# A change to a kernel

A Trainium2 kernel in raw Bass. Each change is traced through the code before it is run; then its result is given, and at the end why.

## The inputs

From the reference program:

~~~python
D_MODEL = 1024
BATCH = 1
SEQ = 256
DEPTH = 2
N_MIXERS = 2
N_POOL_GROUPS = 4
POOL_GROUP = D_MODEL // N_POOL_GROUPS
POOL_WINDOWS = (2, 4, 8, 16)
N_HEADS = 16
QK_NOPE = 64
QK_ROPE = 32
V_HEAD = 64
Q_LORA = D_MODEL // 4
KV_LORA = D_MODEL // 8
ROPE_THETA = 10000.0
D_FF = 11 * D_MODEL // 4
Q_BLOCK = 128
EPS = 1e-6
N_MOD = 9
N_POOL_LAYERS = (DEPTH + 1) // 2
N_MLA_LAYERS = DEPTH // 2
ATTN_SCALE = (QK_NOPE + QK_ROPE) ** -0.5
DEPTH_2 = 1
CONV_DIM = 512
CONV_WIDTH = 3
NSA_HEADS = 8
NSA_KV_GROUPS = 2
NSA_HPG = NSA_HEADS // NSA_KV_GROUPS
NSA_HEAD_DIM = 64
NSA_DIM = NSA_HEADS * NSA_HEAD_DIM
CMP_LEN = 32
CMP_STRIDE = 16
CMP_HIDDEN = 256
SLC_LEN = 64
SLC_TOPN = 8
SLC_FORCE_BONUS = 1e6
WINDOW = 512
NSA_QBLOCK = 64
GDN_HEADS = 4
GDN_HEAD_DIM = 128
GDN_DIM = GDN_HEADS * GDN_HEAD_DIM
GDN_CONV = 4
GDN_CHUNK = 64
N_BRANCH = 3
BRANCH_DIM = 512
D_IN = 3 * CONV_DIM + NSA_DIM + 6 * NSA_KV_GROUPS * NSA_HEAD_DIM + 3 * NSA_HEADS + 4 * GDN_DIM + 2 * GDN_HEADS
def setup_inputs(seed=0):
    out = dict(first_inputs(seed))
    for name, value in second_inputs(seed + 1).items():
        if name != "x":
            out[name + "_2"] = value
    return out
def setup_inputs(seed=0):
    import zlib
    import numpy as np
    out = dict(_drawn_inputs(seed))
    spreads = {}
    factors = {'pool_b': 3.349,
     'mla_q_norm': 4.126,
     'norm_mix_2': 5.455,
     'nsa_qk_gain_2': 57.127,
     'cmp_pe_2': 64.0,
     'gdn_a_log_2': 3.159,
     'gdn_out_gain_2': 64.0,
     'b_gate_2': 24.499,
     'norm_ffn_2': 19.041,
     'b_router_group_2': 26.766,
     'b_router_expert_2': 57.524,
     'cmp_w1_2': 3.42,
     'cmp_w2_2': 3.11}
    for name, (base, spread) in spreads.items():
        noise = np.random.default_rng([zlib.crc32(name.encode()), seed]).standard_normal(out[name].shape)
        drawn = base * np.exp(spread * noise) if base else spread * noise
        out[name] = __import__('jax').numpy.asarray(drawn.astype(out[name].dtype))
    for name, factor in factors.items():
        out[name] = (out[name] * factor).astype(out[name].dtype)
    return out
~~~

## The kernel

This version passes the check below. Parts that the changes do not touch are left out, as marked.

~~~python
from contextlib import ExitStack
import concourse.bass as bass
from concourse import mybir
F32 = mybir.dt.float32
F32R = mybir.dt.float32r
ALU = mybir.AluOpType
ACT = mybir.ActivationFunctionType
AX = mybir.AxisListType
P = 128
S = 256
D = 1024
KT = D // P
TT = S // P
SLOT = KT * P
CHUNK = 3 * SLOT
RING = 6
EPS = 1e-6
DEPTH = 2
NF = 2816 // P
# ... lines 20 to 22 left out
NCMP = 15
# ... lines 24 to 33 left out
BASE = {}
# ... lines 35 to 38 left out
    BASE[_n] = _at
# ... lines 40 to 52 left out
def build(nc, stream, cols_d, ident_d, x_d, masks_d, out_d):
    ctx = ExitStack()
    with ctx:
        def sb(name, shape):
            return ctx.enter_context(nc.sbuf_tensor(name, shape, F32))
        names = {}
        def sem(name):
            if name not in names:
                names[name] = ctx.enter_context(nc.semaphore(name))
            return names[name]
        ring = sb("ring", [P, RING, CHUNK])
        X = sb("X", [P, KT, S])
        h_at = nc.sbuf_base
        H = sb("H", [P, KT, S])
# ... lines 67 to 73 left out
        modC = sb("modC", [P, DEPTH, 3, KT])
        silc = sb("silc", [P, KT])
        rstd = sb("rstd", [P, S])
        act = sb("act", [P, 2, S])
        sg = sb("sg", [P, 2, S])
        eps = sb("eps", [P, 1])
        st = sb("st", [P, 512])
        psA = ctx.enter_context(nc.psum_tensor("psA", [P, 4, 512], F32))
        psG = ctx.enter_context(nc.psum_tensor("psG", [P, 2, 512], F32))
        psS = ctx.enter_context(nc.psum_tensor("psS", [P, 2, 512], F32))
        ident, ones, before = cst[:, 0:P], cst[:, P:2 * P], cst[:, 2 * P:3 * P]
# ... lines 85 to 93 left out
        def chunk(n, a=0, b=CHUNK):
            return ring[:, n % RING, a:b]
        Y, SQ = tiles(0, 2), tiles(2, 2)
# ... lines 97 to 104 left out
        WG = [part(4 + 4 * b, 4).rearrange("p (h n) -> p h n", h=2) for b in range(2)]
        WD = [part(12 + 2 * b, 2).rearrange("p (h n) -> p h n", h=2) for b in range(3)]
        HP = part(18, 4).rearrange("p (h k s) -> p h k s", h=2, k=KT)
# ... lines 108 to 110 left out
        chunk_used, h_ready, x_ready = sem("chunk_used"), sem("h_ready"), sem("x_ready")
        full = [sem(f"chunk_full{j}") for j in range(RING)]
        def arrived(eng, n, i=0):
            if isinstance(i, int):
                eng.wait_ge(full[(n + i) % RING], 16 * ((n + i) // RING + 1))
            else:
                eng.wait_ge(full[n % RING], i * 16 // RING + 16 * (n // RING + 1))
        def take_over(eng, stage):
            arrived(eng, BASE[stage] - 1 + RING)
        class Chain:
            def __init__(self, eng, name):
                self.eng, self.name, self.n = eng, name, {}
            def link(self, ins, name=None):
                name = name or self.name
# ... lines 125 to 130 stand in the diff
                return (lambda k: modA[:, i, s, k:k + 1]), (lambda k: mod[:, i, 24 * s + k:24 * s + k + 1])
            name = "norm_mix" if n == 6 else "norm_ffn"
            return (lambda k: col(name, k)), None
        block = ctx.enter_context(nc.Block())
        @block.sync
        def _(sp):
            sp.dma_start(cols[:, :], cols_d).then_inc(sem("cols_in"), 16)
            sp.dma_start(cst[:, :], ident_d).then_inc(sem("cst_in"), 16)
            for j in range(RING):
                sp.dma_start(ring[:, j, :], stream[j, :, :]).then_inc(full[j], 16)
                if j == 2:
                    sp.dma_start(X[:, :, :], x_d).then_inc(sem("x_in"), 16)
            whole = NCHUNK // RING * RING
            with sp.Fori(1, NCHUNK // RING) as r:
                i = r * RING
                for j in range(RING):
                    sp.wait_ge(chunk_used, i + (j + 1 - RING))
                    sp.dma_start(ring[:, j, :], stream[bass.ds(i + j, 1), :, :].rearrange("o p n -> (o p) n")).then_inc(full[j], 16)
            for n in range(whole, NCHUNK):
                sp.wait_ge(chunk_used, n + 1 - RING)
                sp.dma_start(ring[:, n % RING, :], stream[n, :, :]).then_inc(full[n % RING], 16)
            sp.wait_ge(x_ready, 4 * 9)
            sp.dma_start(out_d, X[:, :, :]).then_inc(sem("out_written"), 16)
# ... lines 154 to 174 left out
        GT = st[:, 0:64].rearrange("p (t c) -> p t c", t=TT)
        GATE = st[:, 64:64 + 48].rearrange("p (t c) -> p t c", t=TT)
        NMAX = st[:, 120:124].rearrange("p (b t) -> p b t", b=2)
        SUM = st[:, 124:128].rearrange("p (b t) -> p b t", b=2)
        FAC = st[:, 128:132].rearrange("p (b t) -> p b t", b=2)
        BETA, GG, GC, EGC, KD, BG, GX = (st[:, 136 + 8 * i:144 + 8 * i] for i in range(7))
# ... lines 181 to 186 stand in the diff
        def unit_col(t, h, n):
            return t[:, n * GH + h:n * GH + h + 1]
        def per_unit(t, n):
            return t[:, n * GH:(n + 1) * GH][:, :, None].to_broadcast([P, GH, P])
# ... lines 191 to 267 left out
        def _(pe):
            def mm(out, lhsT, rhs, start, stop):
                return nc.tensor.matmul(out, lhsT, rhs, start=start, stop=stop, skip_group_check=True)
# ... lines 271 to 279 left out
            def first_ada(j):
# ... lines 281 to 288 left out
                last.then_inc(chunk_used, 1)
            def turn_ada(wide):
                pe.wait_ge(sem("ada_row"), 1 if wide else 2)
                m0, n, per, at = (0, 12, 4, 0) if wide else (12, 6, 2, 512)
                for m in range(n):
                    i, o = m // per, at + (m % per) * P
# ... lines 295 to 312 stand in the diff
                    pe.wait_ge(sem("lo_gu"), i + (t + 1))
                    if t >= 2:
                        pe.wait_ge(sem("act_ready"), i + (t - 1))
                    for u in range(2):
                        out = psG[:, t % 2, u * S:(u + 1) * S]
# ... lines 318 to 325 stand in the diff
                                              stop=(g == h == 0 and k == KT - 1))
                    last.then_inc(sem("gu_ready"), 1)
                def down(i, f, first=False, final=False):
                    t = t0 + f
                    pe.wait_ge(sem("lo_dn"), i + (t + 1))
                    pe.wait_ge(sem("act_ready"), i + (t + 1))
                    for m in range(KT):
                        for g, h in ((1, 0), (0, 1), (0, 0)):
                            last = mm(psA[:, m // 2, (m % 2) * S:(m % 2 + 1) * S],
# ... lines 335 to 341 stand in the diff
                if na:
                    with pe.Fori(0, na // RING) as g:
                        i = g * RING
# ... lines 345 to 359 left out
            def pool():
# ... lines 361 to 371 left out
                last.then_inc(chunk_used, 1)
            def mla():
# ... lines 374 to 471 left out
                for u in range(HEADS):
                    j = (u + 3) // 2
                    if u % 2 == 1 and j < HEADS // 2:
                        pe.wait_ge(sem("mla_kvout"), 8)
                        pe.wait_ge(sem("mla_q"), j)
                        if j in (2, 6):
                            pe.sem_inc(chunk_used, 1)
# ... lines 479 to 486 left out
                pe.sem_inc(chunk_used, 1)
                for m in range(KT):
# ... lines 489 to 494 left out
                    if s == 2 or m == KT - 1:
                        last.then_inc(chunk_used, 1)
            def hybrid():
                c = BASE["hyb"]
                take_over(pe, "hyb")
                def g_step(name, ins):
                    ins.then_inc(sem("gdn_pe"), 1)
# ... lines 502 to 507 left out
                def fill(s):
# ... lines 509 to 544 left out
                    if chunk_ends(s):
                        pe.sem_inc(chunk_used, 1)
# ... lines 547 to 553 left out
                def spread(out, rows, n, t):
                    return mm(out, ident[0:n, t:t + 1].to_broadcast([n, P]), rows, start=True, stop=True)
                arrived(pe, c)
                for t in range(TT):
                    for k in range(KT):
                        pe.wait_ge(h_ready, 8 * 6 + k + 1)
                        last = mm(psS[:, 1, t * 32:(t + 1) * 32], H[:, k, t * P:(t + 1) * P],
                                  chunk(c, k * 32, k * 32 + 32), start=(k == 0), stop=(k == KT - 1))
                g_step("small", last)
                fill(0)
                fill(1)
                fill(2)
                pe.wait_ge(sem("msk_in"), 16)
# ... lines 567 to 822 left out
                for m in range(KT):
# ... lines 824 to 829 left out
                    if s == 2:
                        last.then_inc(chunk_used, 1)
                last.then_inc(sem("hyb_acc"), 1)
            def router():
                c = BASE["out"] + 2
                for t in range(TT):
                    for k in range(KT):
                        pe.wait_ge(h_ready, 8 * 7 + k + 1)
                        a = 2 * SLOT + k * 36
                        last = mm(psS[:, 1, t * 36:(t + 1) * 36], H[:, k, t * P:(t + 1) * P],
                                  chunk(c, a, a + 36), start=(k == 0), stop=(k == KT - 1))
                last.then_inc(chunk_used, 1)
                for t in range(TT):
                    for k in range(KT):
                        last = nc.tensor.transpose(psA[:, 2 * t + k // 4, (k % 4) * P:(k % 4 + 1) * P],
                                                   H[:, k, t * P:(t + 1) * P], ident)
# ... lines 846 to 849 left out
                mm(psS[:, 0, E:2 * E], ones, ASG[:, 0, :], start=False, stop=True).then_inc(sem("rt_cnt"), 1)
                pe.wait_ge(sem("rt_max1"), 1)
                nc.tensor.transpose(psS[0:1, 0, 256:256 + P], blk(22)[:, 128:129], ident).then_inc(sem("rt_max1t"), 1)
# ... lines 853 to 855 left out
            def sparse():
# ... lines 857 to 870 left out
                def gate_up(r, p):
                    pe.wait_ge(sem("sp_xe"), r * 6 + 2 * (p + 1))
                    c = c0 + 8 * p
                    for u in range(2):
                        for k in range(KT):
                            for e in range(2):
                                g = (u * KT + k) * 2 + e
                                if g % 6 == 0:
                                    arrived(pe, c + g // 6, r * 24)
                                last = mm(psS[64 * e:64 * e + 64, u, :], XE[:, k, e * CAP:(e + 1) * CAP],
                                          half(c, g), start=(k == 0), stop=(k == KT - 1))
                                if g % 6 == 5:
                                    last.then_inc(chunk_used, 1)
                    last.then_inc(sem("sp_gu"), 1)
# ... lines 885 to 889 left out
                def down(r, p):
                    pe.wait_ge(sem("sp_htout"), r * 3 + (p + 1))
                    c = c0 + 8 * p
                    for h in range(2):
                        if p < NP - 1 or not isinstance(r, int):
                            pe.wait_ge(sem("sp_xe"), r * 6 + (2 * (p + 1) + h + 1))
                        for f in range(FE):
                            for e in range(2):
# ... lines 898 to 902 left out
                                if g % 6 == 5:
                                    last.then_inc(chunk_used, 1)
# ... lines 905 to 941 left out
                scatter(0, NP - 1, final=True).then_inc(sem("moe_acc"), 1)
            def dense():
                c0, t0 = BASE["moe"], 4 * NF
# ... lines 945 to 958 left out
                def step(r, p):
# ... lines 960 to 962 left out
                    for j in range(8):
                        e, f = divmod(j, FE)
                        pe.wait_ge(sem("act_ready"), r * 24 + (n + j - 1))
# ... lines 966 to 970 left out
                        last.then_inc(sem("gu_ready"), 1)
                    pe.wait_ge(sem("act_ready"), r * 24 + (n + 8))
                    pe.sem_inc(chunk_used, 5)
                    for h in range(2):
                        for f in range(FE):
                            for e in range(2):
# ... lines 977 to 979 left out
                                for m in range(4 * h, 4 * h + 4):
                                    first = isinstance(r, int) and p == 0 and e == f == 0 and m % 2 == 0
# ... lines 982 to 984 left out
                                if g % 6 == 5:
                                    last.then_inc(chunk_used, 1)
# ... lines 987 to 990 left out
                pe.wait_ge(chunk_used, NCHUNK)
                pe.sem_inc(sem("moe_acc"), 1)
            pe.sem_inc(sem("down_done"), 1)
            pe.wait_ge(sem("silc_ready"), 1)
# ... lines 995 to 1004 stand in the diff
            pre_norm(1)
            pool()
            post_norm(1)
            pre_norm(2)
            ffn(NF, NF, 1, ADA[2], 4)
            post_norm(2)
# ... lines 1011 to 1031 left out
        def _(ac):
            A = nc.scalar.activation
            ch = Chain(ac, "act_step")
            def root(dst, ps, scale):
                A(dst, ps, ACT.Sqrt, bias=eps[:, 0:1], scale=scale).then_inc(sem("root_ready"), 1)
            def weight_parts(i, j, c, t, f):
                arrived(ac, c, j)
                if f >= 2:
# ... lines 1040 to 1073 stand in the diff
                    ac.wait_ge(sem("act_ready"), i + (t - 1))
                A(sg[:, t % 2, :], psG[:, t % 2, 0:S], ACT.Silu).then_inc(sem("silu_ready"), 1)
            def ffn(c0, t0, nf, na=0):
                def one(i, f):
                    silu(i, t0 + f)
                    ac.wait_ge(sem("hidden"), i + (t0 + f + 1))
                    A(AP[:, f % 2, 0, :], act[:, f % 2, :], ACT.Copy).then_inc(sem("hidden_hi"), 1)
# ... lines 1081 to 1095 left out
            def mla():
                ac.wait_ge(sem("mla_lat"), 1)
                A(LSQ[:, 0, :], psA[:, 0, 0:S], ACT.Square).then_inc(sem("mla_sq"), 1)
                ac.wait_ge(sem("mla_lat"), 2)
                A(KR, psA[:, 1, 0:S], ACT.Copy).then_inc(sem("mla_sq"), 1)
# ... lines 1101 to 1107 left out
                A(LSQ[:, 2, :], psA[:, 3, 0:S], ACT.Square).then_inc(sem("mla_sq"), 1)
# ... lines 1109 to 1111 left out
                for b in range(4):
                    ac.wait_ge(sem("mla_kv"), b + 1)
                    A(KH[0:64, 4 * b:4 * b + 4:2, :], psA[0:64, b, :].rearrange("p (a s) -> p a s", a=2),
                      ACT.Copy).then_inc(sem("mla_kvout"), 1)
# ... lines 1116 to 1120 left out
                def soft(h):
# ... lines 1122 to 1124 left out
                    for t in range(TT):
                        A(PB[:, h % 4, t * S:(t + 1) * S], psA[:, h % 4, t * S:(t + 1) * S], ACT.Exp,
                          bias=NMAX[:, h % 2, t:t + 1],
# ... lines 1128 to 1134 left out
                for u in range(HEADS):
# ... lines 1136 to 1140 left out
                    A(PTB[:, u % 4, :], psG[:, u % 2, :], ACT.Copy).then_inc(sem("mla_pt"), 1)
                    if (u % 2 == 0 and u) or u == HEADS - 1:
                        p = (u + 1) // 2 - 1 if u == HEADS - 1 else u // 2 - 1
                        ac.wait_ge(sem("mla_pv"), p + 1)
                        A(MO[:, p, :], psS[:, 1, 0:S], ACT.Copy).then_inc(sem("mla_o"), 1)
            def hybrid():
                def g_step(name, ins):
                    ins.then_inc(sem("gdn_act"), 1)
# ... lines 1149 to 1152 left out
                def high(s):
                    c, a = slot_at(s)
                    arrived(ac, c)
                    A(WS[s % 3][:, 0, :], chunk(c, a, a + SLOT), ACT.Copy).then_inc(sem("slot_hi"), 1)
# ... lines 1157 to 1162 left out
                def tick(s):
# ... lines 1164 to 1169 left out
                    if s in (5, 11):
                        dst, src = UK[:, s // 3 - 1:s // 3 + 1, :], pair(s)
                        A(dst[0:64], src[0:64], ACT.Copy)
                        A(dst[64:P, :, 0:S - 1], src[64:P, :, 1:S], ACT.Copy).then_inc(sem("u_act"), 1)
                    elif s in (17, 19):
                        A(UZ[:, s - 17:s - 15, :], pair(s), ACT.Silu).then_inc(sem("u_act"), 1)
                    elif s in (33, 35):
                        A(UQ[:, s - 33:s - 31, :], pair(s), ACT.Copy).then_inc(sem("u_act"), 1)
                    elif s in (37, 39):
                        A(UKV[:, s - 37:s - 35, :], pair(s), ACT.Copy).then_inc(sem("u_act"), 1)
# ... lines 1180 to 1182 left out
                    elif s in (24, 26, 30, 32):
                        t = (24, 26, 30, 32).index(s)
                        ac.wait_ge(sem("ya_ready"), t + 1)
                        A(BM[0][0][:, t, :], CY, ACT.Copy).then_inc(sem("branch_hi"), 1)
# ... lines 1187 to 1190 left out
                for s in range(3):
                    high(s)
                for k in range(KT):
                    ac.wait_ge(h_ready, 8 * 6 + k + 1)
                    A(HY[:, 0, k, :], H[:, k, :], ACT.Copy).then_inc(sem("hy_hi"), 1)
                after("gdn_pe", GP, "small")
                g_step("gt", A(GT, psS[:, 1, 0:64].rearrange("p (t c) -> p t c", t=2), ACT.Copy))
                after("gdn_act", GA, "gt")
                A(GATE, GT[:, :, 0:24], ACT.Sigmoid)
                g_step("sig", A(BETA.rearrange("p (t h) -> p t h", t=2), GT[:, :, 24:28], ACT.Sigmoid))
                after("gdn_dve", GD, "z")
                A(AL, col("a_log", 0, 4), ACT.Exp)
                ch.link(A(EGC, GX, ACT.Abs))
                ch.link(A(EGC, EGC, ACT.Exp, scale=-1.0))
                g_step("ln", A(EGC, EGC, ACT.Ln, bias=ones[:, 0:1]))
# ... lines 1206 to 1237 left out
                for lev in range(1, 7):
                    for y in range(2):
                        ac.wait_ge(sem("gdn_p1"), 2 * lev - 1 + y)
                        A(blk(16)[:, 512 * y:512 * y + 512], psA[:, y, :], ACT.Copy).then_inc(sem("gdn_p1out"), 1)
# ... lines 1242 to 1284 left out
                A(BM[2][0], YG, ACT.Copy).then_inc(sem("branch_hi"), 1)
# ... lines 1286 to 1299 left out
                def copy(p):
# ... lines 1301 to 1304 left out
                    rows, w = (NCMP, S) if y == 0 else (P, 384)
                    A(NPTB[p % 2][0:rows, 0:768].rearrange("p (g s) -> p g s", g=2)[:, :, 0:w],
                      psS[0:rows, 0:2, 0:w], ACT.Copy).then_inc(sem("nsa_pt"), 1)
                def outcome(t):
                    ac.wait_ge(sem("nsa_pv"), 3 * t + 3)
                    A(BM[1][0][:, t, :], psG[:, 1, 0:S], ACT.Copy).then_inc(sem("branch_hi"), 1)
# ... lines 1311 to 1326 left out
            def router():
                ac.wait_ge(sem("rt_htok"), 1)
                A(HTOK.rearrange("p t (b n) -> p (t b) n", b=2), psA[:, :, :], ACT.Copy).then_inc(sem("htok_out"), 1)
# ... lines 1330 to 1332 left out
            def sparse():
                for b in range(NP // 2):
                    ac.wait_ge(sem("sp_gtps"), b + 1)
                    A(SELGT[:, b * 512:(b + 1) * 512], psG[:, b % 2, :], ACT.Copy).then_inc(sem("sp_gt"), 1)
                with ac.Fori(0, NP) as p:
# ... lines 1338 to 1340 left out
                    A(HT.rearrange("p f s -> p (f s)"), psS[:, 0, :], ACT.Copy).then_inc(sem("sp_htout"), 1)
            def dense():
                for j in range(NP):
                    ac.wait_ge(sem("dn_ps"), j + 1)
                    A(GB[:, j * 512:(j + 1) * 512], psG[:, j % 2, :], ACT.Copy).then_inc(sem("dn_bc"), 1)
                with ac.Fori(0, E * FE, 2) as i:
                    silu(i, 4 * NF)
                    silu(i, 4 * NF + 1)
            ac.wait_ge(sem("cols_in"), 16)
# ... lines 1350 to 1371 stand in the diff
            router()
            ac.wait_ge(sem("rt_flag"), 1)
            n = ac.value_load(most[0:1, 0:1], min_val=0, max_val=S)
# ... lines 1375 to 1380 left out
        def _(ve):
# ... lines 1382 to 1384 left out
            def ada(g0, c, j, g=0):
# ... lines 1386 to 1400 left out
                ve.sem_inc(chunk_used, 1)
            def weight_parts(i, c, t, f):
                ve.wait_ge(sem("hi_gu"), i + (t + 1))
                V.tensor_tensor(WG[f % 2][:, 1, :], chunk(c, 0, 2 * SLOT), WG[f % 2][:, 0, :],
                                ALU.subtract).then_inc(sem("lo_gu"), 1)
                ve.wait_ge(sem("hi_dn"), i + (t + 1))
                V.tensor_tensor(WD[f % 3][:, 1, :], chunk(c, 2 * SLOT, CHUNK), WD[f % 3][:, 0, :],
                                ALU.subtract).then_inc(sem("lo_dn"), 1)
                ve.wait_ge(sem("lo_gu"), i + (t + 1))
                ve.wait_ge(sem("lo_dn"), i + (t + 1))
                ve.sem_inc(chunk_used, 1)
            def mod_out(layer, a, n):
                link(V.tensor_tensor(mod[:, layer, a:a + n], psS[:, 1, 0:n],
                                     col("ada_b", 72 * layer + a, n), ALU.add))
                for s in range(3):
                    for q, out in ((1, modA), (2, modC)):
                        end = 24 * s + 8 * q + 8
                        if a < end <= a + n:
                            link(V.scalar_tensor_tensor(out[:, layer, s, :], mod[:, layer, end - 8:end], 1.0,
                                                        col("norm_g", 48 * layer + 16 * s + 8 * (q - 1), 8),
                                                        ALU.add, ALU.mult))
                            if q == 2 and s != 1:
                                link(V.tensor_scalar(out[:, layer, s, :], out[:, layer, s, :], 0.5, None, ALU.mult))
            roots = Chain(ve, "root_used")
            def root(dst):
# ... lines 1426 to 1467 stand in the diff
                    if b < 3:
                        scaled(b + 1)
                    ve.wait_ge(sem("y_scaled"), 4 * n + b + 1)
                    V.tensor_tensor(X[:, 2 * b:2 * b + 2, :], X[:, 2 * b:2 * b + 2, :], Y[:, 2 * b:2 * b + 2, :],
                                    ALU.add).then_inc(x_ready, 1)
                ve.wait_ge(x_ready, 4 * n + 8)
            def ffn(c0, t0, nf, na=0, g0=0):
                def hidden(i, f):
                    ve.wait_ge(sem("silu_ready"), i + (t0 + f + 1))
                    V.tensor_tensor(act[:, f % 2, :], sg[:, f % 2, :], psG[:, f % 2, S:2 * S],
                                    ALU.mult).then_inc(sem("hidden"), 1)
                def low(i, f):
                    ve.wait_ge(sem("hidden_hi"), i + (t0 + f + 1))
                    V.tensor_tensor(AP[:, f % 2, 1, :], act[:, f % 2, :], AP[:, f % 2, 0, :],
                                    ALU.subtract).then_inc(sem("act_ready"), 1)
# ... lines 1483 to 1502 left out
            def sparse():
# ... lines 1504 to 1522 left out
                def ys(p):
                    ve.wait_ge(sem("sp_dn"), p + 1)
                    V.tensor_copy(YS[:, 0:512], psG[:, 0, :]).then_inc(sem("sp_ys"), 1)
                    ve.wait_ge(chunk_used, p * 8 + (BASE["moe"] + 8))
                    V.tensor_copy(YS[:, 512:1024], psG[:, 1, :]).then_inc(sem("sp_ys"), 1)
# ... lines 1528 to 1534 left out
            def dense():
# ... lines 1536 to 1538 left out
                with ve.Fori(0, NP) as p:
                    for j in range(8):
# ... lines 1541 to 1546 left out
                        V.tensor_tensor(HD[:, j, :], sg[:, t % 2, :], psG[:, t % 2, S:2 * S],
                                        ALU.mult).then_inc(sem("act_ready"), 1)
# ... lines 1549 to 1576 left out
                        last.then_inc(sem("y_ready"), 1)
# ... lines 1578 to 1580 left out
            def mla():
# ... lines 1582 to 1606 left out
                def largest(h):
                    ve.wait_ge(sem("mla_score"), h + 1)
                    negate_max(psA[:, h % 4, :].rearrange("p (t s) -> p t s", t=2), h, "mla_max")
                def scaled(h):
                    ve.wait_ge(sem("mla_exp"), 2 * h + 2)
                    link(V.reciprocal(FAC[:, h % 2, :], SUM[:, h % 2, :]))
                    for t in range(TT):
                        last = V.tensor_scalar(PB[:, h % 4, t * S:(t + 1) * S], PB[:, h % 4, t * S:(t + 1) * S],
                                               FAC[:, h % 2, t:t + 1], None, ALU.mult)
                    last.then_inc(sem("mla_p"), 1)
# ... lines 1617 to 1626 left out
            def hybrid():
                def g_step(name, ins, wait=True):
                    ins.then_inc(sem("gdn_dve"), 1)
                    if wait:
                        ve.wait_ge(sem("gdn_dve"), GD[name])
# ... lines 1632 to 1845 left out
                V.tensor_tensor(BM[2][1], YG, BM[2][0], ALU.subtract).then_inc(sem("branch_lo"), 1)
# ... lines 1847 to 1855 left out
                def largest(p):
                    t, y = PAIRS[p]
                    ve.wait_ge(sem("nsa_score"), p + 1)
                    if p >= 2:
                        ve.wait_ge(sem("nsa_tr"), p - 1)
                    buf, top = NPB[p % 2], TP[p % 2]
                    for g in range(2):
                        slope = 2.0 ** (-(g * 4 + t + 1))
                        x, w = buf[:, 384 * g:384 * g + 384], (2 * NCMP if y == 0 else 384)
                        nd = MK[:, M_OK + 2:M_OK + 2 + w] if y == 0 else MK[:, M_ND:M_ND + w]
                        link(V.scalar_tensor_tensor(x[:, 0:w], nd, slope, psA[:, 2 * (p % 2) + g, 0:w],
                                                    ALU.mult, ALU.add))
                        if y == 0:
                            last = V.tensor_reduce(top[:, 2 * g:2 * g + 2],
                                                   x[:, 0:w].rearrange("p (t s) -> p t s", t=2), AX.X, ALU.max)
                        else:
                            V.tensor_reduce(top[:, 2 * g + 1:2 * g + 2], x[:, 0:S], AX.X, ALU.max)
                            last = V.tensor_reduce(top[:, 2 * g:2 * g + 1], x[:, S:384], AX.X, ALU.max)
                    link(last)
                    link(V.tensor_scalar(NM[p % 2], top, -1.0, None, ALU.mult), "nsa_max")
                def scaled(p):
                    t, y = PAIRS[p]
                    ve.wait_ge(sem("nsa_exp"), p + 1)
                    f = FC[p % 2]
                    link(V.reciprocal(f, SM[p % 2]))
                    gate = GATE[:, :, y * 8 + t:y * 8 + t + 5:4].rearrange("p i g -> p g i")
                    f3 = f.rearrange("p (g i) -> p g i", g=2)
                    link(V.tensor_tensor(f3, f3, gate, ALU.mult))
                    for g in range(2):
                        for i in range(TT):
                            a, w = (i * NCMP, NCMP) if y == 0 else ((0, S) if i else (S, P))
                            x = NPB[p % 2][:, 384 * g + a:384 * g + a + w]
                            last = V.tensor_scalar(x, x, f[:, 2 * g + i:2 * g + i + 1], None, ALU.mult)
                    link(last, "nsa_p")
                def outcome_low(t):
                    ve.wait_ge(sem("branch_hi"), 6 + t)
                    V.tensor_tensor(BM[1][1][:, t, :], psG[:, 1, 0:S], BM[1][0][:, t, :], ALU.subtract)\
# ... lines 1893 to 1903 stand in the diff
                outcome_low(3)
                for s in range(71, NFILL):
                    tick(s)
# ... lines 1907 to 1912 left out
            def router():
# ... lines 1914 to 1926 left out
                Z = w[:, 640:656].rearrange("p (i t o) -> p i t o", i=8, t=2)
                for i in range(32):
                    V.memset(W32[:, i:i + 1], float(32 - i))
                for i in range(4):
                    V.memset(W4[:, i:i + 1], float(4 - i))
                ve.wait_ge(chunk_used, BASE["out"] + 3)
                rt = psS[:, 1, 0:72].rearrange("p (t c) -> p t c", t=2)
                b36 = col("b_rt", 0, 36)[:, None, :].to_broadcast([P, 2, 36])
                link(V.tensor_tensor(LGT, rt, b36, ALU.add))
                def first_max(src, weights, out, best, n):
                    link(V.tensor_reduce(Z[:, best], src, AX.X, ALU.max))
                    link(V.tensor_tensor(out, src, Z[:, best].to_broadcast([P, 2, n]), ALU.is_equal))
                    link(V.tensor_tensor(out, out, weights[:, None, :].to_broadcast([P, 2, n]), ALU.mult))
                    link(V.tensor_reduce(Z[:, 7], out, AX.X, ALU.max))
                    link(V.tensor_tensor(out, out, Z[:, 7].to_broadcast([P, 2, n]), ALU.is_equal))
# ... lines 1942 to 1973 left out
            V.memset(eps[:, :], EPS)
            ve.wait_ge(sem("cols_in"), 16)
            link(V.memset(st[:, :], 0.0))
            V.memset(ONE8[:, 7:8], 1.0)
            V.memset(HALVES[0:64, 10:11], 1.0)
# ... lines 1979 to 1985 stand in the diff
            ffn(BASE["ffn0"], 0, NF, ADA[1], 1)
            ve.wait_ge(sem("ada_sum"), 8)
            mod_out(0, 18, 54)
            post_norm(0, (sem("down_done"), NF + 1), 0, 0)
# ... lines 1990 to 1996 stand in the diff
            mod_out(1, 0, 54)
            post_norm(2, (sem("down_done"), 2 * NF + 1), 0, 2)
            pre_norm(3, 2)
            ffn(BASE["ffn2"], 2 * NF, NF, ADA[3], 7)
            ve.wait_ge(sem("ada_sum"), 16)
            mod_out(1, 54, 18)
            post_norm(3, (sem("down_done"), 3 * NF + 1), 1, 0)
# ... lines 2004 to 2008 left out
            post_norm(5, (sem("down_done"), 4 * NF + 1), 1, 2)
# ... lines 2010 to 2021 left out
        def _(po):
            po.wait_ge(sem("gdn_act"), GA["gt"])
# ... lines 2024 to 2071 left out
        both = up.transpose(3, 1, 2, 0, 4).reshape(NF, P, 2 * SLOT)
# ... lines 2073 to 2094 left out
    both = np.concatenate([np.concatenate([plain] + rope), np.concatenate(rope + [plain])], axis=1) * MLA_SCALE
# ... lines 2096 to 2214 left out
~~~

## The check

Each version is built for the chip and then run in the instruction-level simulator with its race detector on. The run must end, and the outputs must be finite and agree with the reference within bounds. A version can fail by a data race, a semaphore race, a deadlock, NaN or inf, wrong values, a read of memory that it has not written, or a refusal by the build. The simulator fills memory that was never written with NaN and refuses most reads of bytes that still belong to an earlier tile. The race detector takes semaphore waits and drains, with what follows from them, as order. Queue order serves between TensorE's matmuls and transposes, except in the row-tile case below; on another engine it does not order a compute instruction's write after an earlier compute instruction's read, whatever the distance. It also counts as data races, when nothing orders them, two engines on one PSUM bank and 32-partition quadrant, reads included; two matmuls from different row tiles of one tiling mode into one bank and quadrant; and two Pool instructions in which different Q7 cores both read or both write the same 16 partitions, the cores being counted from each operand's start partition. A wait on an engine's compute instruction covers its earlier compute instructions. Most reads of SBUF or PSUM bytes last written under another tensor's name are refused, padding included.

## Change 1, to the kernel above

~~~diff
--- before.py
+++ after.py
@@ -125,6 +125,10 @@
                 self.n[name] = self.n.get(name, 0) + 1
                 ins.then_inc(sem(name), 1)
                 self.eng.wait_ge(sem(name), self.n[name])
+        def norm_at(n, post):
+            return 2 * n + 1 if post else min(2 * n, n + 6)
+        def norm_rows(post):
+            return psS[:, 0 if post else 1, S:2 * S]
         def pre_cols(n):
             if n < 6:
                 i, s = divmod(n, 3)
@@ -181,6 +185,7 @@
         AL = st[:, 200:204]
         TOP = st[:, 216:220].rearrange("p (b t) -> p b t", b=2)
         RL = st[:, 208:216]
+        RC = st[:, 400:464]
         ONE8, HALVES = st[:, 224:239], st[:, 240:262]
         NM, SM, FC, TP = ([st[:, a + 4 * b:a + 4 * b + 4] for b in range(2)] for a in (264, 272, 280, 288))
         RKC, KCSQ = st[:, 300:300 + 2 * NCMP], st[:, 332:332 + 2 * NCMP]
@@ -295,18 +300,35 @@
                     last = mm(psS[:, 1, m0 + m:m0 + m + 1], ADR[0:96, o:o + P], ident[0:96, 32 * i:32 * i + 1],
                               start=True, stop=True)
                 last.then_inc(sem("ada_sum"), 1)
-            def pre_norm(n):
+            def squares(k, post, first, final):
+                for g in range(4):
+                    last = mm(psS[32 * g:32 * g + 32, 0 if post else 1, 0:64], ones[:, 0:32],
+                              SQ[:, k, 64 * g:64 * g + 64], start=first, stop=final)
+                return last
+            def spread(n, post):
+                pe.wait_ge(sem("norm_inv"), norm_at(n, post) + 1)
+                for g in range(4):
+                    last = mm(norm_rows(post)[:, 64 * g:64 * g + 64], ident[:, 32 * g:32 * g + 1].to_broadcast([P, P]),
+                              RC, start=(g == 0), stop=True)
+                last.then_inc(sem("norm_row"), 1)
+            def pre_sums(n):
                 for k in range(KT):
                     if k % 2 == 0:
                         pe.wait_ge(sem("pre_sq"), 4 * n + k // 2 + 1)
-                    last = mm(psS[:, 0, 0:S], ones, SQ[:, k, :], start=(k == 0), stop=(k == KT - 1))
+                    last = squares(k, False, k == 0, k == KT - 1)
                 last.then_inc(sem("pre_sum"), 1)
+            def pre_norm(n):
+                pre_sums(n)
+                spread(n, False)
             def post_norm(n):
-                for k in range(KT):
-                    if k % 2 == 0:
-                        pe.wait_ge(sem("post_sq"), 4 * n + k // 2 + 1)
-                    last = mm(psS[:, 0, 0:S], ones, SQ[:, k, :], start=(k == 0), stop=(k == KT - 1))
+                for i, k in enumerate((0, 1, 2, 3, 4, 5, 6, 7) if n == 1 else (0, 1, 2, 3, 6, 7, 4, 5)):
+                    if n != 1 and k == 6:
+                        pe.wait_ge(sem("post_sq_ve"), n - (n > 1) + 1)
+                    elif k % 2 == 0:
+                        pe.wait_ge(sem("post_sq"), 3 * n + (n > 1) + k // 2 + 1)
+                    last = squares(k, True, i == 0, i == KT - 1)
                 last.then_inc(sem("post_sum"), 1)
+                spread(n, True)
             def ffn(t0, nf, layer, na=0, g0=0):
                 def gate_up(i, f):
                     t = t0 + f
@@ -318,8 +340,6 @@
                         w = WG[f % 2][:, :, u * SLOT:(u + 1) * SLOT]
                         for terms in (((1, 0), (0, 1)), ((0, 0),)):
                             for k in range(KT):
-                                if isinstance(i, int) and f == 0 and u == 0:
-                                    pe.wait_ge(sem("h_lo"), 8 * layer + k + 1)
                                 for g, h in terms:
                                     last = mm(out, w[:, g, k * P:(k + 1) * P], HP[:, h, k, :],
                                               start=(u == 0 and k == 0 and g == 1),
@@ -335,7 +355,31 @@
                                       WD[f % 3][:, g, m * P:(m + 1) * P], AP[:, t % 2, h, :],
                                       start=(first and m % 2 == 0 and g == 1), stop=final and g == h == 0)
                     last.then_inc(sem("down_done"), 1)
-                gate_up(0, 0)
+                def first_gate_up():
+                    w = WG[0]
+                    def term(u, g, h, k):
+                        return mm(psG[:, t0 % 2, u * S:(u + 1) * S], w[:, g, u * SLOT + k * P:u * SLOT + (k + 1) * P],
+                                  HP[:, h, k, :], start=(u == 0 and k == 0 and g == h == 0),
+                                  stop=(k == KT - 1 and (g, h) == ((0, 1) if u == 0 else (1, 0))))
+                    pe.wait_ge(sem("hi_gu"), t0 + 1)
+                    if t0 >= 2:
+                        pe.wait_ge(sem("act_ready"), t0 - 1)
+                    for k in range(KT):
+                        pe.wait_ge(sem("h_hi"), 8 * layer + k + 1)
+                        for u in range(2):
+                            term(u, 0, 0, k)
+                    pe.wait_ge(sem("lo_first"), layer + 1)
+                    for k in range(KT):
+                        term(0, 1, 0, k)
+                    for k in range(KT):
+                        pe.wait_ge(sem("h_lo"), 8 * layer + k + 1)
+                        for u in range(2):
+                            term(u, 0, 1, k)
+                    pe.wait_ge(sem("lo_gu"), t0 + 1)
+                    for k in range(KT):
+                        last = term(1, 1, 0, k)
+                    last.then_inc(sem("gu_ready"), 1)
+                first_gate_up()
                 gate_up(0, 1)
                 down(0, 0, first=True)
                 whole = (nf - 2) // RING * RING
@@ -995,10 +1039,11 @@
             for j in range(4):
                 first_ada(j)
                 if j == 2:
-                    pre_norm(0)
+                    pre_sums(0)
             turn_ada(True)
             for j in range(4, 6):
                 first_ada(j)
+            spread(0, False)
             turn_ada(False)
             ffn(0, NF, 0, ADA[1], 1)
             post_norm(0)
@@ -1040,34 +1085,53 @@
                     ac.wait_ge(sem("down_done"), i + (t - 1))
                 A(WG[f % 2][:, 0, :], chunk(c, 0, 2 * SLOT), ACT.Copy).then_inc(sem("hi_gu"), 1)
                 A(WD[f % 3][:, 0, :], chunk(c, 2 * SLOT, CHUNK), ACT.Copy).then_inc(sem("hi_dn"), 1)
+            def norm_root(post):
+                A(RC, psS[:, 0 if post else 1, 0:64], ACT.Sqrt, bias=eps[:, 0:1], scale=1.0 / D)\
+                    .then_inc(sem("norm_root"), 1)
+            def high_gate_up(c):
+                arrived(ac, c)
+                A(WG[0][:, 0, :], chunk(c, 0, 2 * SLOT), ACT.Copy).then_inc(sem("hi_gu"), 1)
+            def high_down(c):
+                A(WD[0][:, 0, :], chunk(c, 2 * SLOT, CHUNK), ACT.Copy).then_inc(sem("hi_dn"), 1)
             def pre_norm(n, layer=None):
                 for b in range(4):
                     ac.wait_ge(x_ready, 4 * n + b + 1)
                     A(SQ[:, 2 * b:2 * b + 2, :], X[:, 2 * b:2 * b + 2, :], ACT.Square).then_inc(sem("pre_sq"), 1)
+                ac.wait_ge(sem("pre_sum"), n + 1)
+                norm_root(False)
                 if n == 0:
-                    ac.wait_ge(sem("pre_sum"), 1)
-                    root(rstd[:, :], psS[:, 0, 0:S], 1.0 / D)
                     for j, w in ((3, 512), (5, 256)):
                         ac.wait_ge(chunk_used, j + 1)
                         A(ADR[0:96, 512 * (j // 4):512 * (j // 4) + w], psA[0:96, j // 4, 0:w], ACT.Copy)\
                             .then_inc(sem("ada_row"), 1)
+                    high_gate_up(BASE["ffn0"])
                 if layer is not None:
-                    weight_parts(0, 0, BASE[f"ffn{layer}"], NF * layer, 0)
-                if n:
-                    ac.wait_ge(sem("pre_sum"), n + 1)
-                    root(rstd[:, :], psS[:, 0, 0:S], 1.0 / D)
-                if layer is not None:
+                    high_down(BASE[f"ffn{layer}"])
                     shift = pre_cols(n)[1]
                     for k in range(KT):
                         ac.wait_ge(h_ready, 8 * n + k + 1)
                         A(HP[:, 0, k, :], H[:, k, :], ACT.Identity, bias=shift(k)).then_inc(sem("h_hi"), 1)
                     weight_parts(0, 0, BASE[f"ffn{layer}"] + 1, NF * layer + 1, 1)
-            def post_norm(n):
-                for b in range(4):
-                    ac.wait_ge(sem("y_ready"), 4 * n + b + 1)
-                    A(SQ[:, 2 * b:2 * b + 2, :], Y[:, 2 * b:2 * b + 2, :], ACT.Square).then_inc(sem("post_sq"), 1)
+            def post_norm(n, done, i, s, layer=None):
+                A(st[:, 470:471], eps[:, 0:1], ACT.Sqrt)
+                if n != 1:
+                    ac.wait_ge(*done)
+                for b in range(4 if n == 1 else 3):
+                    if n == 1:
+                        ac.wait_ge(sem("y_ready"), b + 1)
+                    y = Y[:, 2 * b:2 * b + 2, :].rearrange("p k s -> p (k s)") if n == 1 else psA[:, b, :]
+                    A(SQ[:, 2 * b:2 * b + 2, :].rearrange("p k s -> p (k s)"), y, ACT.Square)\
+                        .then_inc(sem("post_sq"), 1)
                 ac.wait_ge(sem("post_sum"), n + 1)
-                root(rstd[:, :], psS[:, 0, 0:S], 1.0 / D)
+                norm_root(True)
+                if n != 1:
+                    for k in range(2, 6):
+                        last = A(Y[:, k, :], psA[:, k // 2, (k % 2) * S:(k % 2 + 1) * S], ACT.Copy,
+                                 scale=modC[:, i, s, k:k + 1])
+                        if k % 2 == 1:
+                            last.then_inc(sem("y_mod"), 1)
+                if layer is not None:
+                    high_gate_up(BASE[f"ffn{layer}"])
             def silu(i, t):
                 ac.wait_ge(sem("gu_ready"), i + (t + 1))
                 if t >= 2:
@@ -1350,22 +1414,22 @@
             A(silc[:, :], col("c", 0, 8), ACT.Silu).then_inc(sem("silc_ready"), 1)
             pre_norm(0, 0)
             ffn(BASE["ffn0"], 0, NF, ADA[1])
-            post_norm(0)
+            post_norm(0, (sem("down_done"), NF + 1), 0, 0)
             pre_norm(1)
-            post_norm(1)
+            post_norm(1, None, 0, 1, 1)
             pre_norm(2, 1)
             ffn(BASE["ffn1"], NF, NF, ADA[2])
-            post_norm(2)
+            post_norm(2, (sem("down_done"), 2 * NF + 1), 0, 2, 2)
             pre_norm(3, 2)
             ffn(BASE["ffn2"], 2 * NF, NF, ADA[3])
-            post_norm(3)
+            post_norm(3, (sem("down_done"), 3 * NF + 1), 1, 0)
             nc.scalar.dma_start(MK, masks_d).then_inc(sem("msk_in"), 16)
             pre_norm(4)
             mla()
-            post_norm(4)
+            post_norm(4, (chunk_used, BASE["mla"] + 7), 1, 1, 3)
             pre_norm(5, 3)
             ffn(BASE["ffn3"], 3 * NF, NF)
-            post_norm(5)
+            post_norm(5, (sem("down_done"), 4 * NF + 1), 1, 2)
             pre_norm(6)
             hybrid()
             pre_norm(7)
@@ -1426,42 +1490,81 @@
                 n = roots.n.get("root_used", 0) + 1
                 ve.wait_ge(sem("root_ready"), n)
                 roots.link(V.reciprocal(dst, dst))
+            def inverse(n, post):
+                ve.wait_ge(sem("norm_root"), norm_at(n, post) + 1)
+                V.reciprocal(RC, RC).then_inc(sem("norm_inv"), 1)
+            def inverse_there(n, post):
+                ve.wait_ge(sem("norm_row"), norm_at(n, post) + 1)
+            def low_first(layer):
+                ve.wait_ge(sem("hi_gu"), NF * layer + 1)
+                V.tensor_tensor(WG[0][:, 1, 0:SLOT], chunk(BASE[f"ffn{layer}"], 0, SLOT), WG[0][:, 0, 0:SLOT],
+                                ALU.subtract).then_inc(sem("lo_first"), 1)
+            def low_second(layer):
+                c = BASE[f"ffn{layer}"]
+                V.tensor_tensor(WG[0][:, 1, SLOT:2 * SLOT], chunk(c, SLOT, 2 * SLOT), WG[0][:, 0, SLOT:2 * SLOT],
+                                ALU.subtract).then_inc(sem("lo_gu"), 1)
+                ve.wait_ge(sem("hi_dn"), NF * layer + 1)
+                V.tensor_tensor(WD[0][:, 1, :], chunk(c, 2 * SLOT, CHUNK), WD[0][:, 0, :],
+                                ALU.subtract).then_inc(sem("lo_dn"), 1)
+                ve.wait_ge(sem("lo_first"), layer + 1)
+                ve.wait_ge(sem("lo_dn"), NF * layer + 1)
+                ve.sem_inc(chunk_used, 1)
             def pre_norm(n, layer=None):
                 if layer is not None and n:
-                    weight_parts(0, BASE[f"ffn{layer}"], NF * layer, 0)
+                    low_first(layer)
                 if n:
-                    root(rstd[:, :])
+                    inverse(n, False)
+                inverse_there(n, False)
+                rows = norm_rows(False)
                 scale, shift = pre_cols(n)
                 if layer is not None or shift is None:
                     for k in range(KT):
-                        V.scalar_tensor_tensor(H[:, k, :], X[:, k, :], scale(k), rstd[:, :],
+                        V.scalar_tensor_tensor(H[:, k, :], X[:, k, :], scale(k), rows,
                                                ALU.mult, ALU.mult).then_inc(h_ready, 1)
                 else:
                     for b in range(2):
                         link(V.tensor_tensor(H[:, 4 * b:4 * b + 4, :], X[:, 4 * b:4 * b + 4, :],
-                                             rstd[:, None, :].to_broadcast([P, 4, S]), ALU.mult))
+                                             rows[:, None, :].to_broadcast([P, 4, S]), ALU.mult))
                         for k in range(4 * b, 4 * b + 4):
                             V.tensor_scalar(H[:, k, :], H[:, k, :], scale(k), shift(k),
                                             ALU.mult, ALU.add).then_inc(h_ready, 1)
                 if n == 0:
-                    weight_parts(0, BASE["ffn0"], 0, 0)
+                    low_first(0)
                 if layer is not None:
                     for k in range(KT):
                         ve.wait_ge(sem("h_hi"), 8 * layer + k + 1)
                         V.scalar_tensor_tensor(HP[:, 1, k, :], H[:, k, :], shift(k), HP[:, 0, k, :],
                                                ALU.add, ALU.subtract).then_inc(sem("h_lo"), 1)
+                    low_second(layer)
                     weight_parts(0, BASE[f"ffn{layer}"] + 1, NF * layer + 1, 1)
-            def post_norm(n, done, layer, s, from_acc=True):
-                if from_acc:
+            def post_norm(n, done, layer, s):
+                y4 = Y[:, 6:8, :].rearrange("p k s -> p (k s)")
+                m = n - (n > 1)
+                if n != 1:
                     ve.wait_ge(*done)
-                    for b in range(4):
-                        V.tensor_copy(Y[:, 2 * b:2 * b + 2, :], psA[:, b, :].rearrange("p (a s) -> p a s", a=2))\
-                            .then_inc(sem("y_ready"), 1)
-                root(rstd[:, :])
+                    link(V.tensor_copy(y4, psA[:, 3, :]))
+                    link(V.tensor_tensor(SQ[:, 6:8, :], Y[:, 6:8, :], Y[:, 6:8, :], ALU.mult), "post_sq_ve")
+                    ve.wait_ge(sem("post_sq"), 3 * n + (n > 1) + 1)
+                    for k in range(2):
+                        last = V.tensor_scalar(Y[:, k, :], psA[:, 0, k * S:(k + 1) * S], modC[:, layer, s, k:k + 1],
+                                               None, ALU.mult)
+                    link(last)
+                inverse(n, True)
+                if n != 1:
+                    for k in (6, 7):
+                        last = V.tensor_scalar(Y[:, k, :], Y[:, k, :], modC[:, layer, s, k:k + 1], None, ALU.mult)
+                    link(last)
+                inverse_there(n, True)
                 def scaled(b):
-                    for k in range(2 * b, 2 * b + 2):
-                        last = V.scalar_tensor_tensor(Y[:, k, :], Y[:, k, :], modC[:, layer, s, k:k + 1],
-                                                      rstd[:, :], ALU.mult, ALU.mult)
+                    if n == 1:
+                        for k in range(2 * b, 2 * b + 2):
+                            last = V.scalar_tensor_tensor(Y[:, k, :], Y[:, k, :], modC[:, layer, s, k:k + 1],
+                                                          norm_rows(True), ALU.mult, ALU.mult)
+                    else:
+                        if b in (1, 2):
+                            ve.wait_ge(sem("y_mod"), 2 * m + b)
+                        last = V.tensor_tensor(Y[:, 2 * b:2 * b + 2, :], Y[:, 2 * b:2 * b + 2, :],
+                                               norm_rows(True)[:, None, :].to_broadcast([P, 2, S]), ALU.mult)
                     last.then_inc(sem("y_scaled"), 1)
                 scaled(0)
                 for b in range(4):
@@ -1893,11 +1996,11 @@
                         .then_inc(sem("branch_lo"), 1)
                 largest(0)
                 for p in range(11):
+                    scaled(p)
+                    largest(p + 1)
                     tick(48 + 2 * p)
                     if p and p % 3 == 0:
                         outcome_low(p // 3 - 1)
-                    scaled(p)
-                    largest(p + 1)
                     tick(49 + 2 * p)
                 scaled(11)
                 tick(70)
@@ -1979,7 +2082,7 @@
             V.memset(HALVES[64:P, 11:12], 1.0)
             ve.wait_ge(sem("x_in"), 16)
             ve.sem_inc(x_ready, 4)
-            root(rstd[:, :])
+            inverse(0, False)
             ve.wait_ge(sem("ada_sum"), 2)
             mod_out(0, 0, 18)
             pre_norm(0, 0)
@@ -1990,7 +2093,7 @@
             pre_norm(1)
             ve.wait_ge(h_ready, 16)
             pool()
-            post_norm(1, None, 0, 1, from_acc=False)
+            post_norm(1, None, 0, 1)
             pre_norm(2, 1)
             ffn(BASE["ffn1"], NF, NF, ADA[2], 4)
             ve.wait_ge(sem("ada_sum"), 14)
~~~

### Trace

1. The diff, hunk by hunk.
 - `norm_at`, `norm_rows`: norm numbering. Rows at `psS[:, 0 or 1, 256:512]`, bank 0 for post and bank 1 for pre.
 - `RC = st[:, 400:464]`: new name.
 - PE `squares`, `spread`, `pre_sums`, `post_norm`: psS columns 0:64 and 256:512, semaphores `norm_inv`, `norm_row`, `post_sq_ve`.
 - PE `gate_up` loses its `h_lo` wait; `first_gate_up` is new: psG, `h_hi`, `lo_first`, `lo_gu`.
 - PE opening: `pre_sums(0)`, `spread(0, False)` around `turn_ada`.
 - ACT: `norm_root`, split high parts, `post_norm` reading psA, `y_mod`, a write to `st[:, 470:471]`; new call arguments.
 - VE: `inverse`, `inverse_there`, `low_first`, `low_second`, norms reading `rows` in PSUM.
 - VE hybrid: `scaled`/`largest` moved ahead of `tick`.
 - VE opening and `post_norm(1)` call.

2. Norm counts. Pre n=0..5 gives 0,2,..,10; post gives 1,3,..,11; pre 6 gives min(12,12)=12; pre 7 gives min(14,13)=13. Each norm raises `norm_root`, `norm_inv` and `norm_row` once, so waits of 1..14 follow the sequence exactly.

3. `squares`. Output `psS[32*g:32*g+32, b, 0:64]` for g=0..3, K=128. Each quadrant gets its own start at k=0, and the Trainium skill's PSUM page states that the clearing covers only the quadrants written, so the four groups do not erase each other. All have one row tile. `spread` picks partition 32g of RC by `ident[:, 32 * g:32 * g + 1]`; g=0 clears the bank over all quadrants, and g=1..3 write columns with clear bits and overwrite. The values land in 256+64g, as required.

4. Who writes RC before its first read? VE's `link(V.memset(st...))` is waited on before `x_ready` rises by 4; ACT's squares wait on `x_ready`, and `norm_root` waits on `pre_sum`. VE inverts after `norm_root`; PE reads after `norm_inv`. The next `norm_root` waits on a later PE sum, which covers the earlier `spread`. RC closes.

5. Opening, bank 1. Could `turn_ada(True)`, which writes `psS[:, 1, 0:12]`, meet ACT's read of 0:64? It waits for `ada_row` 1, raised by an ACT copy behind `norm_root`. Could `turn_ada(False)` meet VE's row reads? VE waits `ada_sum` 2 before `mod_out` and `pre_norm(0, 0)`. PE's following feed-forward needs `h_lo`, issued after all the row reads. No cycle: `spread(0)` needs `norm_inv` 1, which VE gives before waiting on `ada_sum`.

6. Post counts. ACT raises `post_sq` 3,4,3,3,.. times, so totals before n are 0,3,7,10, equal to `3 * n + (n > 1)`. `post_sq_ve` waits 1 at n=0, 2 at n=2, 3 at n=3. `y_mod` 2m+1 covers k=2,3 and 2m+2 covers k=4,5. For n=1, `y_ready` b+1 fits the pool being the sole raiser in the printed flow. The dummy write at column 470 reads initialised `eps`.

7. Post banks. Does ACT's psA read collide with VE's? ACT squares banks 0,1,2. VE reads bank 3, then bank 0 only after the first `post_sq`. ACT's later copies touch banks 1 and 2. Post rows are in psS bank 0, while the following `pre_sums` writes bank 1. Disjoint banks, no conflict.

8. `first_gate_up`. The start is only on u=0,k=0, hi by hi; u=1 then overwrites into clear bits. `lo_first` guards the first half of the low weights, `lo_gu` the second, `h_lo` the low activations. VE's order is `low_first`, H, `h_lo`, `low_second`; ACT's `hi_gu` comes earlier. No deadlock. `chunk_used` rises only after `lo_dn`, with ACT's reads already covered by `hi_gu` and `hi_dn`.

9. Now the rows' lifetime in bank 1 for norms without a feed-forward. At n=6, `pre_cols` returns shift None, so VE runs for k=0..7 `V.scalar_tensor_tensor(H[:, k, :], X[:, k, :], scale(k), rows, ...).then_inc(h_ready, 1)` with rows = `psS[:, 1, 256:512]`, all partitions. One PSUM input is legal. Who writes bank 1 next? PE in `hybrid`: `pe.wait_ge(h_ready, 8 * 6 + k + 1)`, then `last = mm(psS[:, 1, t * 32:(t + 1) * 32], ...)`. With t=0,k=0 the wait is for 49, raised by VE's first instruction. VE's k=1..7 instructions still read bank 1 in all four quadrants.
 Is there another wait between? `take_over` and `arrived(pe, c)` wait for ring chunks only, not for VE. Lines 547 to 553 are left out, but the per-k wait makes sense only if PE may run behind VE k by k.

10. Middle and last trips at n=6. PE k=3 waits 52, while VE k=4..7 may be reading. Only k=7 (wait 56) follows all the row reads. Thus seven matmuls of t=0 write the bank with unfinished VE reads. Different columns do not help: the skill's PSUM page says that TensorE writes and VectorE reads on one bank and quadrant collide even at disjoint columns. Formerly `rstd` in SBUF was read here, so the pipelining was harmless.

11. The same at n=7. `router` is printed from its first line: wait for `h_ready` 57, then `mm(psS[:, 1, t * 36:(t + 1) * 36], ...)`. VE is still at k=1..7 reading `psS[:, 1, 256:512]`. No wait in `router` orders them.

12. The hybrid move of `scaled`/`largest` before `tick`: `scaled(p)` needs `nsa_exp` p+1 and `largest(p+1)` needs `nsa_score` p+2; PE's side is left out, so a cycle cannot be shown or excluded on printed lines.

13. Weighing. Counts, flags, RC and the ring handover hold. The fault in steps 9 to 11 is unordered on every schedule: PE writes psS bank 1 after the first `h_ready` of the norm while VE goes on reading the norm row in that bank. The race detector counts that as a data race by bank and quadrant. A deadlock from step 12 is only possible. The forecast is a data race, a PSUM bank conflict at the hybrid's small projection.

Verdict before the run: it fails with a data race (chance of passing: 7 in 100).

### Result

The version failed with a data race.

~~~text
PsumBankConflict: PSUM bank conflict (core 0): PE WRITE(psS) and the earlier DVE READ(psS) both use PSUM bank 7, partitions 0-31, and nothing orders them: the earlier instruction is DVE instruction #806 and engine PE is only synchronized with DVE instructions through #799.
Prior Instruction I-12741 : DVE TensorScalarPtr out=[dt.float32@H_set+1792:[[2048, 128], [1, 256]]] in=[dt.float32@X_set+1792:[[2048, 128], [1, 256]], dt.float32@cols_set+271:[[448, 128], [1, 1]], dt.float32@psS_set+768:[[1024, 128], [1, 256]]] op0=AluOpType.mult reverse0=False op1=AluOpType.mult reverse1=False apply_transpose=False is_tensor_scalar_addr=False is_scalar_tensor_tensor=True is_tensor_tensor_scan=False negate_second_output=False  update:S[h_ready]++1
Current Instruction I-5161 :  PE Matmult wait:S[h_ready]>=49 out=[dt.float32@psS_set+512:[[1024, 128], [1, 32]]] in=[dt.float32@ring_set:[[18432, 128], [1, 32]], dt.float32@H_set:[[2048, 128], [1, 128]]] start_tensor_calc=True stop_tensor_calc=False tile_size=(128, 128) tile_position=(0, 0) 
~~~

## Trying a fix

Steps 9 and 10 found it. PE's `Matmult` waits for `h_ready` 49 and is synchronized with DVE through #799; DVE #806, the k = 7 instruction (H_set+1792), still reads psS_set+768 in bank 7. Step 11's `router` needs the same cure: wait for all eight.

~~~diff
--- before.py
+++ after.py
@@ -601,5 +601,5 @@
                 for t in range(TT):
                     for k in range(KT):
-                        pe.wait_ge(h_ready, 8 * 6 + k + 1)
+                        pe.wait_ge(h_ready, 8 * 6 + KT)
                         last = mm(psS[:, 1, t * 32:(t + 1) * 32], H[:, k, t * P:(t + 1) * P],
                                   chunk(c, k * 32, k * 32 + 32), start=(k == 0), stop=(k == KT - 1))
@@ -879,5 +879,5 @@
                 for t in range(TT):
                     for k in range(KT):
-                        pe.wait_ge(h_ready, 8 * 7 + k + 1)
+                        pe.wait_ge(h_ready, 8 * 7 + KT)
                         a = 2 * SLOT + k * 36
                         last = mm(psS[:, 1, t * 36:(t + 1) * 36], H[:, k, t * P:(t + 1) * P],
~~~

Counts 56 and 64 each follow the norm's eighth read of the row, so PE's first write to that bank is ordered behind all of them. The vector engine needs nothing from these matmuls before it raises those counts, so the waits add no cycle. What remains is what the first fault hid: the reordered `scaled` and `largest` against left-out PE lines, and `RC` against left-out uses of `st` in the hybrid. Passing is more likely than not. Chance of passing: 77 in 100.

The patched version passed the check.

The run confirms that both patched waits pass the check; the patched version was not run on a chip. It cures the fault and adds only the order that a row left in that bank requires. It gives up the overlap of the first small-projection and router matmuls with the rest of the norm. The router wait was not tested alone. The forecast's doubts about `scaled`/`largest` and `RC` concerned left-out lines, and neither led to a failure.

## Why change 1 failed

The deciding rule is the check's: two engines on one PSUM bank and quadrant must be ordered, reads included, whatever the columns.

Before the change these lines were protected because VE read the norm factor from `rstd` in SBUF. PE's count for slice k then had only the data of `H` to order.

A chip is at risk too: the Trainium skill's PSUM page measured TensorE-write against VectorE-read collisions, disjoint columns included, with error 1004 and wrong data read.

The trace in hindsight. The forecast was right, and by the true cause. Steps 9 and 10 decided it, and the message names that very matmul.

One step is false in part. Step 8: "VE's order is `low_first`, H, `h_lo`, `low_second`" fails for layer 0, where `if n == 0:` and `low_first(0)` stand after the H loop. No deadlock follows.

Step 11's router fault has the same form but never came to a message; the patched version orders it too. Step 6 on `y_ready` and step 12 rested on left-out lines. The patched version keeps the `scaled`/`largest` move and the new counts, and its run ended, so there was no deadlock there.

To carry over. When a change makes an operand read from PSUM instead of SBUF, check every other engine's access to that bank and quadrant, read or write, at any column: a per-k wait that orders the data of H does not order the later k reads of the row.
